# A change to a kernel

A Trainium2 kernel in Tile. Each change is traced through the code before it is run; then its result is given, and at the end why.

## The inputs

From the reference program:

~~~python
D_MODEL = 1024
BATCH = 1
SEQ = 512
DEPTH = 2
HEAD_DIM = 64
ROPE_THETA = 10000.0
NORM_EPS = 1e-6
NEG = -1e30
BRANCH_W = D_MODEL // 2
N_BRANCH = 4
NSA_HEADS = BRANCH_W // HEAD_DIM
NSA_KV = 2
NSA_R = NSA_HEADS // NSA_KV
CMP_LEN = 32
CMP_STRIDE = 16
CMP_HIDDEN = 256
SEL_LEN = 64
SEL_TOPK = 16
NSA_WINDOW = 512
SEL_Q_CHUNK = 32
FORCE_BONUS = 1e3
SWA_HEADS = BRANCH_W // HEAD_DIM
SWA_KV = 2
SWA_R = SWA_HEADS // SWA_KV
SWA_WINDOW = 128
Q_BLOCK = 128
CONV_CH = BRANCH_W
CONV_WIDTH = 31
POOL_CH = BRANCH_W
POOL_WINDOWS = (2, 4, 8, 16)
POOL_GROUPS = 4
POOL_GROUP_CH = POOL_CH // POOL_GROUPS
D_FF = ((8 * D_MODEL // 3) + 127) // 128 * 128
FFN_CONV_WIDTH = 3
IN_SIZES = (
    NSA_HEADS * HEAD_DIM,
    3 * 2 * NSA_KV * HEAD_DIM,
    3 * NSA_HEADS,
    SWA_HEADS * HEAD_DIM,
    2 * SWA_KV * HEAD_DIM,
    2 * CONV_CH,
    POOL_CH,
)
IN_COLS = sum(IN_SIZES)
kernel_name = "hybrid_nsa_conformer_pool_swa_block"
_drawn_inputs = setup_inputs
def setup_inputs(seed: int = 0) -> dict:
    key = jax.random.key(seed)
    ks = jax.random.split(key, 24)
    f32 = jnp.float32
    L = DEPTH
    def nrm(k, shape, scale):
        return jax.random.normal(k, shape, f32) * scale
    return {
        "x": nrm(ks[0], (BATCH, SEQ, D_MODEL), 1.0),
        "norm_mix_pre": 1.0 + nrm(ks[1], (L, D_MODEL), 0.05),
        "norm_mix_post": 1.0 + nrm(ks[2], (L, D_MODEL), 0.05),
        "norm_ffn_pre": 1.0 + nrm(ks[3], (L, D_MODEL), 0.05),
        "norm_ffn_post": 1.0 + nrm(ks[4], (L, D_MODEL), 0.05),
        "w_in": nrm(ks[5], (L, D_MODEL, IN_COLS), D_MODEL ** -0.5),
        "nsa_cmp_pos": nrm(ks[6], (L, 2, CMP_LEN, HEAD_DIM), 0.1),
        "nsa_cmp_w1": nrm(ks[7], (L, 2, CMP_LEN * HEAD_DIM, CMP_HIDDEN), (CMP_LEN * HEAD_DIM) ** -0.5),
        "nsa_cmp_w2": nrm(ks[8], (L, 2, CMP_HIDDEN, HEAD_DIM), CMP_HIDDEN ** -0.5),
        "swa_sinks": nrm(ks[9], (L, SWA_HEADS), 0.5),
        "conv_w": nrm(ks[10], (L, CONV_WIDTH, CONV_CH), CONV_WIDTH ** -0.5),
        "conv_b": nrm(ks[11], (L, CONV_CH), 0.01),
        "conv_ln_g": 1.0 + nrm(ks[12], (L, CONV_CH), 0.05),
        "conv_ln_b": nrm(ks[13], (L, CONV_CH), 0.01),
        "pool_w": nrm(ks[14], (L, POOL_GROUPS, POOL_GROUP_CH, POOL_GROUP_CH), POOL_GROUP_CH ** -0.5),
        "pool_scale": 1.0 + nrm(ks[15], (L, POOL_CH), 0.1),
        "w_branch": nrm(ks[16], (L, N_BRANCH, BRANCH_W, D_MODEL), BRANCH_W ** -0.5),
        "w_gate": nrm(ks[17], (L, D_MODEL, N_BRANCH * D_MODEL), D_MODEL ** -0.5),
        "w_o": nrm(ks[18], (L, D_MODEL, D_MODEL), D_MODEL ** -0.5),
        "ffn_w_up": nrm(ks[19], (L, D_MODEL, 2 * D_FF), D_MODEL ** -0.5),
        "ffn_conv_w": nrm(ks[20], (L, FFN_CONV_WIDTH, 2 * D_FF), FFN_CONV_WIDTH ** -0.5),
        "ffn_conv_b": nrm(ks[21], (L, 2 * D_FF), 0.01),
        "ffn_w_down": nrm(ks[22], (L, D_FF, D_MODEL), D_FF ** -0.5),
    }
def setup_inputs(seed=0):
    import zlib
    import numpy as np
    out = dict(_drawn_inputs(seed))
    spreads = {}
    factors = {'swa_sinks': 7.055, 'conv_b': 4.637, 'conv_ln_b': 8.0, 'ffn_conv_b': 4.932}
    for name, (base, spread) in spreads.items():
        noise = np.random.default_rng([zlib.crc32(name.encode()), seed]).standard_normal(out[name].shape)
        drawn = base * np.exp(spread * noise) if base else spread * noise
        out[name] = jnp.asarray(drawn.astype(out[name].dtype))
    for name, factor in factors.items():
        out[name] = (out[name] * factor).astype(out[name].dtype)
    return out
~~~

## The kernel

This version passes the check below. Parts that the changes do not touch are left out, as marked.

~~~python
from collections import deque
from contextlib import ExitStack
import numpy as np
import concourse.bass as bass
import concourse.tile as tile
from concourse import mybir
F32 = mybir.dt.float32
F32R = mybir.dt.float32r
AF = mybir.ActivationFunctionType
ALU = mybir.AluOpType
AX = mybir.AxisListType
PSUM = bass.MemoryType.PSUM
DRAM = bass.MemoryType.DRAM
L = 2
D = 1024
S = 512
DFF = 2816
NP_ = DFF // 128
EPS = 1e-6
BIG = 1e30
C_GELU = 0.7978845608028654
O_AKV = 512
O_AG = 1280
O_DQ = 1304
O_DKV = 1816
O_B = 2072
O_C = 3096
WMAX = 1024
def unit_width(k):
    return {"vt": 816, "w2": 640, "pw": 512, "up": 512}.get(k[0], 1024)
P_CW, P_CB, P_LG, P_LB, P_PS, P_FW, P_FB, P_POS, P_SK = 0, 124, 128, 132, 136, 140, 272, 316, 348
NPRM = 356
C_COS, C_SIN, C_CM, C_DM, C_CMP, C_RM, C_PT, C_BD, C_ID = 0, 512, 1024, 1536, 1792, 1920, 1924, 1988, 1992
NCST = 2120
NG = 60
NRAW = 3
NSPL = 4
MANUAL = {mybir.EngineType.SP}
LT = 3
SCA = 2
SCD = 3
F_C = 2.5
F_T = 2.8
F_V = 1.6
Y_X = 2.0
Y_G = 6.0
Y_R = 3.0
Y_K = 6.0
T_R = 1.0
T_K = 3.0
T_A = 5.5
T_Q = 3.0
T_C = 5.0
W_LO = 0.22
SLACK = 0.9
SLACK0 = 0.6
SLACK2 = 1.5
MAXB = 1.5
H_2 = 1.0
H_T = 3.0
class Null:
    def __getattr__(self, n):
        return self
    def __call__(self, *a, **k):
        return self
    def __getitem__(self, i):
        return self
    def __enter__(self):
        return self
    def __exit__(self, *a):
        return False
def build(tc, x, wts, prm, gains, cst, out, order=None):
    nc = tc.nc
    recording = order is None
    order = [] if recording else order
    V, A, G, T, SP = nc.vector, nc.scalar, nc.gpsimd, nc.tensor, nc.sync
    with ExitStack() as ctx:
        pool = lambda name, bufs, **k: ctx.enter_context(tc.tile_pool(name=name, bufs=bufs, **k))
        pc = pool("cst", 1)
        pw = pool("w", 1)
        pg = pool("g", 1)
        ps_ = pool("ps", 1, space=PSUM)
        pd = pool("dr", 1, space=DRAM)
        ctx.enter_context(tc.manual_schedule(engines=MANUAL))
        uid = [0]
        def nm(s):
            uid[0] += 1
            return f"{s}{uid[0]}"
        def slot(w=512, dt=F32, name="g"):
            return pg.tile([128, w], dt, tag="g", bufs=NG, name=nm(name))
        def small(w=8, name="sm"):
            return pg.tile([128, w], F32, tag="sm", bufs=32, name=nm(name))
        def bank(name="ps"):
            return ps_.tile([128, 512], F32, tag="ps", bufs=8, name=nm(name))
        def f(t):
            return t.bitcast(F32)
        def dram(src, offset, ap):
            return src if recording else bass.AP(tensor=src.tensor, offset=src.offset + offset, ap=ap)
        offs = []
        o = 0
        for _, k in order:
            offs.append(o)
            o += 128 * unit_width(k)
        pos = {"dma": 0, "spl": 0, "use": 0}
        raw, parts = {}, {}
        def w_early(i):
            if recording:
                return
            raw[i] = [slot(name="br") for _ in range(2)]
            for h in range(2):
                SP.dma_start(raw[i][h], dram(wts, offs[i] + h * 512, [[1024, 128], [1, 512]]))
        def w_dma():
            while pos["dma"] < len(order) and sum(not isinstance(r, list) for r in raw.values()) < NRAW:
                i = pos["dma"]
                w = unit_width(order[i][1])
                if i not in raw:
                    raw[i] = pw.tile([128, WMAX], F32, tag="raw", bufs=NRAW, name=nm("raw"))
                    SP.dma_start(raw[i][:, :w], dram(wts, offs[i], [[w, 128], [1, w]]))
                pos["dma"] += 1
        def w_split(q, roomy=False):
            if recording:
                return
            while pos["spl"] <= min(q, len(order) - 1):
                i = pos["spl"]
                w_dma()
                w = unit_width(order[i][1])
                r = raw.pop(i)
                if roomy:
                    hs, ls = [], []
                    for c in range(0, w, 512):
                        n = min(512, w - c)
                        hi, lo = slot(dt=F32R, name="bh"), slot(dt=F32R, name="bl")
                        src = r[c // 512] if isinstance(r, list) else r[:, c:c + n]
                        A.activation(hi[:, :n], src, AF.Copy)
                        V.tensor_tensor(lo[:, :n], src, f(hi[:, :n]), op=ALU.subtract)
                        hs.append(hi)
                        ls.append(lo)
                    parts[i] = (hs, ls)
                else:
                    hi = pw.tile([128, WMAX], F32R, tag="whi", bufs=NSPL, name=nm("whi"))
                    lo = pw.tile([128, WMAX], F32R, tag="wlo", bufs=NSPL, name=nm("wlo"))
                    for c, s in ((0, r[0]), (512, r[1])) if isinstance(r, list) else ((0, r[:, :w]),):
                        n = 512 if isinstance(r, list) else w
                        A.activation(hi[:, c:c + n], s, AF.Copy)
                        V.tensor_tensor(lo[:, c:c + n], s, f(hi[:, c:c + n]), op=ALU.subtract)
                    parts[i] = (hi, lo)
                pos["spl"] += 1
                w_dma()
        def w_ahead(n=NSPL - 1):
            w_split(pos["use"] - 1 + n)
        def w_get(l, key):
            if recording:
                order.append((l, key))
                return nc, nc
            assert order[pos["use"]] == (l, key), (order[pos["use"]], key)
            w_split(pos["use"])
            p = parts.pop(pos["use"])
            pos["use"] += 1
            return p
        def wc(w, c, n=128):
            if isinstance(w, list):
                return w[c // 512][:, c % 512:c % 512 + n]
            return w[:, c:c + n]
        bg = deque()
        clk = {"pe": 0.0, "dve": 0.0, "slack": SLACK}
        def pe(us):
            clk["pe"] += us
        def dve(us):
            clk["dve"] = max(clk["dve"], clk["pe"]) + us
        def behind():
            return clk["dve"] - clk["pe"]
        due = []
        def later(us, fn):
            due.append([us, fn])
            due.sort(key=lambda e: e[0])
        def flush():
            while due:
                due.pop(0)[1]()
        def pump(us):
            for e in due:
                e[0] -= us
            while due and due[0][0] <= 0.0:
                due.pop(0)[1]()
            pe(us)
            dve(W_LO * us)
            while bg and behind() < clk["slack"]:
                bg.popleft()()
        MM = 0.2133
        def mm(o, lhsT, rhs, start, stop, **kw):
            T.matmul(o, lhsT=lhsT, rhs=rhs, start=start, stop=stop, **kw)
        def t_group(ps, l, key, hi, lo):
            w, wl = w_get(l, key)
            n = len(hi)
            for kt in range(n):
                c = kt * 128
                mm(ps, wc(w, c), hi[kt], kt == 0, False)
                mm(ps, wc(w, c), lo[kt], False, False)
                mm(ps, wc(wl, c), hi[kt], False, kt == n - 1)
                if kt == n // 2:
                    w_ahead()
                if kt % 2 == 1:
                    pump(6 * MM)
                    yield 6 * MM
        def proj(ps, l, key):
            return t_group(ps, l, key, [hT_hi[:, k, :] for k in range(8)], [hT_lo[:, k, :] for k in range(8)])
        def run(g):
            for _ in g:
                pass
        def hilo(src, scale=1.0, name="hl"):
            dve(0.62)
            hi = slot(dt=F32R, name=name + "h")
            lo = slot(dt=F32R, name=name + "l")
            if scale == 1.0:
                A.activation(hi, src, AF.Copy)
                V.tensor_tensor(lo, src, f(hi), op=ALU.subtract)
            else:
                A.activation(hi, src, AF.Copy, scale=scale)
                V.scalar_tensor_tensor(lo, src, scale, f(hi), op0=ALU.mult, op1=ALU.subtract)
            return hi, lo
        def load_gain(l, j):
            r = []
            for h in range(2):
                g = slot(name="gain")
                SP.dma_start(g, dram(gains, (l * 4 + j) * D + h * 512, [[0, 128], [1, 512]]))
                r.append(g)
            return r
        def load_x(src, t):
            hs = []
            for h in range(2):
                s = slot(name="xr")
                SP.dma_start(s, src[t * 128:(t + 1) * 128, h * 512:(h + 1) * 512])
                hs.append(s)
            return hs
        def rstd(a0, a1):
            v = small()
            V.tensor_scalar(v[:, 0:1], a0, EPS, a1, op0=ALU.add, op1=ALU.add)
            G.tensor_tensor(v[:, 1:2], v[:, 0:1], mhalf[:, 0:1], op=ALU.pow)
            return v[:, 1:2]
        def sumsq(src):
            j = slot(name="junk")
            a = small()
            A.activation(j, src, AF.Square, scale=1.0 / 32.0, accum_out=a[:, 0:1])
            return a[:, 0:1]
        class PreNorm:
            def __init__(self, gain):
                self.gain, self.sq, self.r, self.y = gain, {}, {}, {}
            def square(self, t, xs):
                self.sq[t] = (xs, [sumsq(xs[h]) for h in range(2)])
            def root(self, t):
                self.r[t] = rstd(*self.sq[t][1])
            def scale(self, t):
                xs = self.sq.pop(t)[0]
                self.y[t] = []
                for h in range(2):
                    o = slot(name="yn")
                    V.scalar_tensor_tensor(o, xs[h], self.r[t], self.gain[h], op0=ALU.mult, op1=ALU.mult)
                    self.y[t].append(o)
            def turn(self, *ts):
                bs = {}
                for t in ts:
                    y = self.y.pop(t)
                    for h in range(2):
                        bs[t, h] = bank("tr")
                        for k in range(4):
                            T.transpose(bs[t, h][:, k * 128:k * 128 + 128], y[h][:, k * 128:k * 128 + 128], ident)
                        bv = bs[t, h].rearrange("p (k t) -> p k t", k=4)
                        A.activation(hT_hi[:, h * 4:h * 4 + 4, t * 128:t * 128 + 128], bv, AF.Copy)
                for h in range(2):
                    for t in ts:
                        r = slice(h * 4, h * 4 + 4), slice(t * 128, t * 128 + 128)
                        bv = bs[t, h].rearrange("p (k t) -> p k t", k=4)
                        V.tensor_tensor(hT_lo[:, r[0], r[1]], bv, f(hT_hi[:, r[0], r[1]]), op=ALU.subtract)
        region = ExitStack()
        def in_order(*engines):
            region.enter_context(tc.manual_schedule(engines=set(engines)))
        E_A, E_V, E_T = mybir.EngineType.Activation, mybir.EngineType.DVE, mybir.EngineType.PE
        def head(l, keys, hooks):
            ws = [w_get(l, k) for k in keys]
            banks = [bank("hd") for _ in keys]
            for p in range(2):
                q = slice(p * 256, p * 256 + 256)
                for m, (w, wl) in enumerate(ws):
                    for kt in range(8):
                        c = kt * 128
                        mm(banks[m][:, q], wc(w, c), hT_hi[:, kt, q], kt == 0, False)
                        mm(banks[m][:, q], wc(wl, c), hT_hi[:, kt, q], False, False)
                    for kt in range(8):
                        mm(banks[m][:, q], wc(w, kt * 128), hT_lo[:, kt, q], False, kt == 7)
                        if kt == 0:
                            hooks.get(p * len(keys) + m + 0.5, lambda: None)()
                    hooks.get(p * len(keys) + m + 1.0, lambda: None)()
                    if p == 1 or m >= 2:
                        w_ahead()
            region.close()
            return banks
        def boundary(l, name, act, nu, gp, gn, xsrc, store):
            last = gn is None
            TAIL = 4
            gpost = load_gain(l, gp)
            pre, yg, xn, r = {}, {}, {}, {}
            def one(hf, t, u, w, wl, k):
                kt = 2 * u + k
                hi, lo = act[kt]
                c = k * 512
                q = slice(t * 128, t * 128 + 128)
                mm(banks[t], hi[:, q], wc(w, c, 512), kt == 0, False)
                mm(banks[t], hi[:, q], wc(wl, c, 512), False, False)
                mm(banks[t], lo[:, q], wc(w, c, 512), False, kt == 2 * nu - 1)
            def w_tail():
                q = pos["use"] + TAIL - 1
                w_split(q - 1)
                w_split(q if last else q + 1, True)
            banks = [bank("tk") for _ in range(4)]
            for u in range(nu):
                w, wl = w_get(l, (name, 0, u))
                if u < nu - 1:
                    for k in range(2):
                        for t in range(4):
                            one(0, t, u, w, wl, k)
                        if k == 0:
                            w_ahead()
                else:
                    for t in range(4):
                        for k in range(2):
                            one(0, t, u, w, wl, k)
                        if t == 1:
                            w_ahead()
                            if nu == TAIL:
                                w_tail()
                        a = sumsq(banks[t])
                        o = slot(name="yg")
                        V.tensor_tensor(o, banks[t], gpost[0], op=ALU.mult)
                        pre[t] = (o, a)
            xres = {t: load_x(xsrc, t) for t in range(2)}
            pn = None if last else PreNorm(load_gain(*gn))
            banks = [bank("tk") for _ in range(4)]
            for u in range(nu - TAIL):
                w, wl = w_get(l, (name, 1, u))
                for k in range(2):
                    for t in range(4):
                        one(1, t, u, w, wl, k)
# ... lines 342 to 349 left out
            def a(t):
                s = sumsq(banks[t])
                o = slot(name="yg")
                V.tensor_tensor(o, banks[t], gpost[1], op=ALU.mult)
                yg[t] = (pre[t][0], o)
                r[t] = rstd(pre[t][1], s)
            def b(t):
                xn[t] = []
                for h in range(2):
                    o = slot(name="xn")
                    V.scalar_tensor_tensor(o, yg[t][h], r[t], xres[t][h], op0=ALU.mult, op1=ALU.add)
                    SP.dma_start(store[t * 128:(t + 1) * 128, h * 512:(h + 1) * 512], o)
                    xn[t].append(o)
                if t < 2:
                    xres[t + 2] = load_x(xsrc, t + 2)
                if not last:
                    pn.square(t, xn.pop(t))
            def some(t, units):
                for u, (w, wl) in units:
                    for k in range(2):
                        one(1, t, u, w, wl, k)
# ... lines 371 to 387 left out
        ident = pc.tile([128, 128], F32, name="ident")
        cs = pc.tile([128, NCST - 128], F32, name="cs")
# ... lines 390 to 397 left out
        mhalf = pc.tile([128, 16], F32, name="mhalf")
        G.memset(mhalf, -0.5)
        hT_hi = pc.tile([128, 8, 512], F32R, name="hT_hi")
        hT_lo = pc.tile([128, 8, 512], F32R, name="hT_lo")
        scr = {}
        for l in range(L):
            scr[l, 0] = pd.tile([S, D], F32, name=f"scr{l}a")
            if l < L - 1:
                scr[l, 1] = pd.tile([S, D], F32, name=f"scr{l}b")
        def load_prm(l):
            t = pc.tile([128, NPRM + 8], F32, tag="prm", bufs=1, name=nm("prm"))
            SP.dma_start(t[:, :NPRM], prm[l])
            return t
# ... lines 411 to 425 left out
        def stack(dst, row, src, srow):
            G.dma_start(f(dst[row:row + 32, :]), f(src[srow:srow + 32, :]))
        def stack_q(r1, r2, h):
            q = slot(dt=F32R, name="Q")
            for i, s in enumerate((r1[0], r2[0], r1[1], r2[1])):
                stack(q, 32 * i, s, 32 * h)
            return q
        def stack_k(r1, r2, p):
            ks = []
            for part in range(2):
                k = slot(dt=F32R, name="K")
                for i in range(2):
                    stack(k, 64 * i, r1[part], p)
                    stack(k, 64 * i + 32, r2[part], p)
                ks.append(k)
            return ks
        hooks = {}
        for l in range(L):
# ... lines 444 to 489 left out
            def stack_a(r, bi, g):
                K[bi, g] = stack_k(*r, (bi * 2 + g) * 32)
                done.add(("ka", bi, g))
# ... lines 493 to 513 left out
                def put(h):
                    Q[name, g][h] = stack_q(*r, h)
                    done.add((name, g, h))
# ... lines 517 to 519 left out
            X = {(kv, jq): slot(dt=F32R, name="X") for kv in range(2) for jq in range(4)}
# ... lines 521 to 668 left out
                def parts_():
                    uC[i] = hilo(p)
                    done.add(("c", i))
                later(T_C, parts_)
            def c_mix():
                w, wl = w_get(l, ("pw",))
                for i in range(4):
                    b = bank()
# ... lines 677 to 710 left out
                def first():
                    dve(0.35)
                    acc[i] = slot(name="acc")
                    V.tensor_scalar(acc[i], ct[i], w[:, 30:31], None, op0=ALU.mult)
                def tap(k):
                    dve(0.66)
                    V.scalar_tensor_tensor(acc[i][:, k:], ct[i][:, :512 - k], w[:, 30 - k:31 - k], acc[i][:, k:],
                                           op0=ALU.mult, op1=ALU.add)
                def fin():
                    dve(0.4)
                    del ct[i]
                    V.tensor_scalar(acc[i], acc[i], 0.5, pr[:, P_CB + i:P_CB + i + 1], op0=ALU.mult, op1=ALU.add)
                    done.add(("conv", i))
                bg.extend([first] + [lambda k=k: tap(k) for k in range(1, 31)] + [fin])
            def b_proj(i):
                pa = bank()
                yield from proj(pa, l, ("b", i))
                pg_ = bank()
                yield from proj(pg_, l, ("b", 4 + i))
                dve(0.66)
                th = slot(name="bth")
                A.activation(th, pg_, AF.Tanh, scale=0.5)
                ct[i] = slot(name="ct")
                V.scalar_tensor_tensor(ct[i], th, 1.0, pa, op0=ALU.add, op1=ALU.mult)
                conv_ops(i)
# ... lines 736 to 765 left out
            def kd_proj():
# ... lines 767 to 777 left out
                def parts_():
                    dve(1.24)
                    for r in (r1, r2):
                        hi, lo = slot(dt=F32R, name="kh"), slot(dt=F32R, name="kl")
                        A.activation(hi[0:64, :], r, AF.Copy)
                        V.tensor_tensor(lo[0:64, :], r, f(hi[0:64, :]), op=ALU.subtract)
                        hl.append((hi, lo))
                def put(g):
                    K[2, g] = stack_k(hl[0], hl[1], 32 * g)
                    done.add(("kd", g))
# ... lines 788 to 791 left out
            def cmp_scores(g):
# ... lines 793 to 807 left out
                p3 = p.rearrange("p (m n) -> p m n", n=32)
                mx, sm = small(16, "cmx"), small(16, "csm")
                V.tensor_tensor(p4, b.rearrange("p (t h n) -> p t h n", t=4, h=4),
                                cmpm[:, :, None, :].to_broadcast([128, 4, 4, 32]), op=ALU.add)
                V.tensor_reduce(mx, p3, AX.X, ALU.min)
                V.tensor_tensor(p3, p3, mx[:, :, None].to_broadcast([128, 16, 32]), op=ALU.subtract)
                later(1.0, lambda: A.activation(p, p, AF.Exp, scale=-1.0))
                pcT[g] = p, sm
            def cmp_norm(g):
                flush()
                dve(1.5)
                p, sm = pcT[g]
                p3 = p.rearrange("p (m n) -> p m n", n=32)
                V.tensor_reduce(sm, p3, AX.X, ALU.add)
                V.reciprocal(sm, sm)
                V.tensor_tensor(sm.rearrange("p (t h) -> p t h", t=4), sm.rearrange("p (t h) -> p t h", t=4),
                                gav[:, :, g * 4:g * 4 + 4], op=ALU.mult)
                V.tensor_tensor(p3, p3, sm[:, :, None].to_broadcast([128, 16, 32]), op=ALU.mult)
                pcT[g] = p
            def cmp_trans(g):
                pe(0.43)
                b = bank("cmpT")
                for t in range(4):
                    q = slice(t * 128, t * 128 + 128)
                    T.transpose(b[:, q], pcT[g][:, q], ident)
                pcT[g] = hilo(b, name="pcT")
            sm_state = {}
            def scale_p(p, r, on_act):
                if on_act:
                    A.activation(p, p, AF.Copy, scale=r)
                else:
                    V.tensor_scalar(p, p, r, None, op0=ALU.mult)
            def scores(u):
# ... lines 841 to 843 left out
                k1, k2 = K[br - 1, g]
                mn, sm = small(), small()
                pe(1.2)
                dve(1.8)
                b1, b2, b3 = bank("sC"), bank("sB"), bank("sA")
                p1, p2, p3 = slot(name="P"), slot(name="P"), slot(name="P")
                P = {3: p3, 2: p2[:, 0:384], 0: p2[:, 384:512], 1: p1[:, 0:256]}
                B = {3: b3, 2: b2[:, 0:384], 0: b2[:, 384:512], 1: b1[:, 0:256]}
                for i in (1, 2, 0, 3):
                    W = 128 * (i + 1)
# ... lines 854 to 856 left out
                for i in (1, 2, 0, 3):
                    V.tensor_tensor_reduce(P[i], B[i], cm[:, 384 - 128 * i:512], 1.0, 3e38, ALU.add, ALU.min,
                                           mn[:, i:i + 1])
                    A.activation(P[i], P[i], AF.Exp, bias=mn[:, i:i + 1], scale=-1.0, accum_out=sm[:, i:i + 1])
                sm_state[u] = P, sm
            def norm_p(u):
                dve(0.9)
                br, h = u
                P, sm = sm_state[u]
                V.reciprocal(sm[:, 0:4], sm[:, 0:4])
                V.tensor_tensor(sm[:, 0:4], sm[:, 0:4], gav[:, :, br * 8 + h], op=ALU.mult)
                for i in (3, 1, 2, 0):
                    scale_p(P[i], sm[:, i:i + 1], i >= SCA)
                sm_state[u] = P
            def trans(u):
                P = sm_state[u]
# ... lines 873 to 875 left out
                B = {0: ba, 1: bb[:, 0:384], 3: bb[:, 384:512], 2: bc[:, 0:256]}
# ... lines 877 to 888 left out
                def join():
                    dve(0.65)
                    tmp = slot(name="ot")
                    A.activation(tmp[0:64, :], b[64:128, :], AF.Copy)
                    k = n, h // 2
                    if h % 2 == 0:
                        ob[k] = slot(name="ob")
                    V.tensor_tensor(ob[k][(h % 2) * 64:(h % 2) * 64 + 64, :], b[0:64, :], tmp[0:64, :], op=ALU.add)
                def parts_():
                    O[n, h // 2] = hilo(ob.pop((n, h // 2)), name="oA")
                    if h == 7:
                        done.add(flag)
# ... lines 901 to 903 left out
            def vtile(br, g, j):
                return Vt[br][j // 2][:, j % 2, g, :]
            def pv(u):
                br, h = u
                g = h // 4
                PT = sm_state.pop(u)
# ... lines 910 to 924 left out
            def d_scores(u):
# ... lines 926 to 928 left out
                k1, k2 = K[2, g]
                mn, sm = small(), small()
                pA, pB = slot(name="P"), slot(name="P")
                pe(0.85)
                dve(1.4)
                bA, bB = bank("sA"), bank("sB")
                P, B = {}, {}
# ... lines 936 to 944 left out
                for i in range(4):
                    V.tensor_tensor_reduce(P[i], B[i], dm[:, (128 if i == 0 else 0):256], 1.0, nsink[:, h:h + 1],
                                           ALU.add, ALU.min, mn[:, i:i + 1])
                    A.activation(P[i], P[i], AF.Exp, bias=mn[:, i:i + 1], scale=-1.0, accum_out=sm[:, i:i + 1])
                es = small()
                A.activation(es[:, 0:4], mn[:, 0:4], AF.Exp, bias=pr[:, P_SK + h:P_SK + h + 1])
                sm_state[u] = P, sm, es
            def d_norm_p(u):
                dve(0.8)
                P, sm, es = sm_state[u]
                V.tensor_tensor(sm[:, 0:4], sm[:, 0:4], es[:, 0:4], op=ALU.add)
                V.reciprocal(sm[:, 0:4], sm[:, 0:4])
                for i in range(4):
                    scale_p(P[i], sm[:, i:i + 1], i >= SCD)
                sm_state[u] = P
            def d_trans(u):
                P = sm_state[u]
# ... lines 962 to 976 left out
            def d_pv(u):
                h = u[1]
                g = h // 4
                PT = sm_state.pop(u)
                b = bank("o")
                for j in range(4):
                    vs = vtile(2, g, j)
                    o = b[:, j * 128:min(512, j * 128 + 256)]
                    mm(o, vs, PT[j][0], j == 0, False, skip_group_check=True)
                    mm(o, vs, PT[j][1], False, j == 3, skip_group_check=True)
                pe(0.75)
                combine(3, h, b, "D")
            SC = {"cmp": lambda u: cmp_scores(u[1]), "d": d_scores}
            TR = {"cmp": lambda u: cmp_trans(u[1]), "d": d_trans}
            PV = {"cmp": lambda u: None, "d": d_pv}
            NP = {"cmp": lambda u: cmp_norm(u[1]), "d": d_norm_p}
# ... lines 993 to 1128 left out
def _tables():
# ... lines 1130 to 1135 left out
    c[:, C_COS:C_COS + 512] = np.tile(np.cos(ang).T, (4, 1))
    c[:, C_SIN:C_SIN + 512] = np.tile(np.sin(ang).T, (4, 1))
# ... lines 1138 to 1152 left out
def _pack(inp, order):
    r = np.arange
    w_in, w_gate, w_br = inp["w_in"], inp["w_gate"], inp["w_branch"]
    def kt(w):
        k, n = w.shape
        return w.reshape(k // 128, 128, n).transpose(1, 0, 2).reshape(128, -1)
    def akv(b, kv, g, lo, n):
        return O_AKV + ((b * 2 + kv) * 2 + g) * 64 + lo + r(n)
    cat = np.concatenate
    def unit(l, k):
        W = w_in[l]
# ... lines 1164 to 1168 left out
        if n in ("KA", "KB"):
            lo = 0 if n == "KA" else 32
            return kt(W[:, cat([akv(b, 0, g, lo, 32) for b in (1, 2) for g in (0, 1)])])
        if n in ("qa", "qd"):
            base = 0 if n == "qa" else O_DQ
# ... lines 1174 to 1183 left out
        if n == "vt":
            cols = cat([akv(1, 1, 0, 0, 128), akv(2, 1, 0, 0, 128), O_DKV + 128 + r(128), O_AG + r(24)])
            return kt(W[k[1] * 256:k[1] * 256 + 256][:, cols])
        if n == "pw":
            return inp["pool_w"][l].transpose(1, 0, 2).reshape(128, 512)
        if n == "c":
# ... lines 1190 to 1221 left out
def kernel(**inputs):
# ... lines 1223 to 1231 left out
    args = {n: nc.dram_tensor(n, a.shape, F32, kind="ExternalInput").ap() for n, a in arrays.items()}
    o = nc.dram_tensor("out_0_dram", (S, D), F32, kind="ExternalOutput").ap()
    with tile.TileContext(nc, schedule_with_timeline_sim=True) as tc:
        build(tc, out=o, order=order, **args)
    r = run_bass_kernel_spmd(nc, [arrays], core_ids=[0])
    return r.results[0]["out_0_dram"].reshape(1, S, D)
~~~

## The check

Each version is built for the chip and then run in the instruction-level simulator with its race detector on. The run must end, and the outputs must be finite and agree with the reference within bounds. A version can fail by a data race, a semaphore race, a deadlock, NaN or inf, wrong values, a read of memory that it has not written, or a refusal by the build. The simulator fills memory that was never written with NaN and refuses most reads of bytes that still belong to an earlier tile. Tile gives a tile its slot at its first write; tiles of one tag take their slots in the order in which the code first writes them, while other ready work may be reordered; a deadlock over slots is found when the kernel is built.

## Change 1, to the kernel above

~~~diff
--- before.py
+++ after.py
@@ -89,7 +89,7 @@
         def slot(w=512, dt=F32, name="g"):
             return pg.tile([128, w], dt, tag="g", bufs=NG, name=nm(name))
         def small(w=8, name="sm"):
-            return pg.tile([128, w], F32, tag="sm", bufs=32, name=nm(name))
+            return pg.tile([128, w], F32, tag="sm", bufs=26, name=nm(name))
         def bank(name="ps"):
             return ps_.tile([128, 512], F32, tag="ps", bufs=8, name=nm(name))
         def f(t):
@@ -137,8 +137,8 @@
                         ls.append(lo)
                     parts[i] = (hs, ls)
                 else:
-                    hi = pw.tile([128, WMAX], F32R, tag="whi", bufs=NSPL, name=nm("whi"))
-                    lo = pw.tile([128, WMAX], F32R, tag="wlo", bufs=NSPL, name=nm("wlo"))
+                    hi = pw.tile([128, WMAX + 4], F32R, tag="whi", bufs=NSPL, name=nm("whi"))
+                    lo = pw.tile([128, WMAX + 4], F32R, tag="wlo", bufs=NSPL, name=nm("wlo"))
                     for c, s in ((0, r[0]), (512, r[1])) if isinstance(r, list) else ((0, r[:, :w]),):
                         n = 512 if isinstance(r, list) else w
                         A.activation(hi[:, c:c + n], s, AF.Copy)
~~~

### Trace

1. Hunk 1: `small()` keeps its [128, w] F32 tiles and tag "sm", and drops from 32 slots to 26. Hunk 2: the `whi` and `wlo` tiles in the non-roomy branch of `w_split` grow from [128, 1024] to [128, 1028] F32R; `NSPL` = 4 slots per tag stays, and so do the slices `hi[:, c:c + n]`. No PSUM bank, explicit semaphore or DMA is touched.

2. Does space still hold? A tag's slot is its largest tile. `small(16, "cmx")` is the widest printed, 16 × 4 = 64 bytes, so six fewer slots free 384 bytes per partition. A wide weight slot goes from 4096 to 4112 bytes; padded to a multiple of 32 it is 4128. Two tags × 4 slots × 32 = 256 bytes more. Net is 128 bytes less; without padding it is 128 more against 384 less. The passing version's total is not exceeded.

3. Does any read reach the new columns 1024..1027, which nobody writes? Writes: with a list source, c = 0 and 512 with n = 512, ending at 1024; otherwise c = 0, n = w, at most 1024. The printed matmul reads of these tiles go through `wc`: `w[:, c:c + n]`. In `t_group` c runs 0, 128, ..., 896 for n = 8, so the last ends at 1024. In `one`, c = k * 512 with k in 0, 1 and n = 512, ending at 1024. In `head`, the last c is 896. All stop at 1024, so the four columns stay padding.

4. Does the new row length alter an address or an operand rule? Slices take dim 0 as one row of 1028 elements and step 1 within it. The Trainium skill asks that an operand start at a multiple of its element size and that dim 0 step exactly one row. 4128 and 4112 are multiples of 4, and the row step follows the tile's shape. The DMA writes `raw`, still WMAX wide, so `r[:, :w]` and the source match. Contraction size, stationary width 128 and moving width 512 or 256 are unchanged.

5. Could a whole-tile view of w break on 1028? The printed uses slice first. `vt`, `w2` and `pw` units are narrower than the tile, so their users must already choose columns; the bodies of `c_mix`, `v_proj` and `compress` are partly left out and are not guessed at.

6. Can 26 "sm" slots deadlock? A block needs a first write whose slot waits on a tile with an access in the same instruction or later in code. So the count is of tiles live in code order. First trip, `boundary`, first half: `sumsq(banks[t])` makes one tile for each of t = 0..3, held in `pre`: 4 live.

7. Second half: `a(t)` makes s and the `rstd` tile v. That `rstd` is the last reader of `pre[t][1]` and s; v lives until `b(t)`. `pn.square` makes two per t, `root` makes one and is their last reader, and `scale` is the last reader of that one. Even with nothing released across all four t, the total is 4 + 4 + 4 + 8 + 4 = 24, below 26. The order of these calls is partly left out, but no order exceeds 24 from this function.

8. Attention: `scores` makes mn and sm per unit, and sm is last read in `norm_p`. `d_scores` makes mn, sm and es; `d_norm_p` reads sm and es last. mn ends at the Exp calls. `cmp_scores` makes mx and sm, two per g, so four for both groups; sm ends in `cmp_norm`. Filling 26 with sliding-window units needs more than eight scored and not yet normalised. Each such unit also holds pA and pB, and its pipeline of scores, norm, transpose and PV is a short one by the SC, NP, TR, PV tables. The driver `step` and `main_gen` are partly left out.

9. Could a layer-long holder narrow it? `nsink` is indexed by h up to 7 and might come from `small`; its allocation is not printed. One such tile gives 24 + 1 = 25 at the extreme of step 7, still within 26. `gav` has 24 columns for each of four t and cannot be a `small(16)` tile; `mhalf` comes from `pc`.

10. Does earlier reuse expose a race? A reused slot's first write waits for all accessors of its previous tile, with semaphores made by Tile. DVE, ACT and GpSimd accesses such as the `pow` in `rstd` are seen as ordinary tile accesses. Fewer slots only bring that wait sooner.

11. Weighing: space shrinks, new columns are never read, and printed live counts stay at or below 24 or 25. The riskiest point is the "sm" slot wait in `boundary`, closed by `V.tensor_scalar(v[:, 0:1], a0, EPS, a1, op0=ALU.add, op1=ALU.add)`, the last read of both sums. Unseen users of `small` leave a modest deadlock risk. The forecast is a pass.

Verdict before the run: it passes the check (chance of passing: 88 in 100).

### Result

The version passed the check. It also gave the right result on a Trainium2 chip.

## Why change 1 passed

A near version was refused by the build:

~~~text
ValueError: Not enough space for pool "g" with 121.875 kb per partition, max_allocated=0 in MemoryType.SB. There was 121.8125 kb per partition left
  Pool allocated at kernel.py:78
  line 1235, in kernel: build(tc, out=o, order=order, **args)
  line 77, in build: with ExitStack() as ctx:
~~~

From that version to this one:

~~~diff
--- before.py
+++ after.py
@@ -90,5 +90,5 @@
             return pg.tile([128, w], dt, tag="g", bufs=NG, name=nm(name))
         def small(w=8, name="sm"):
-            return pg.tile([128, w], F32, tag="sm", bufs=30, name=nm(name))
+            return pg.tile([128, w], F32, tag="sm", bufs=26, name=nm(name))
         def bank(name="ps"):
             return ps_.tile([128, 512], F32, tag="ps", bufs=8, name=nm(name))
~~~

The easiest place to break was SBUF space. The message fixes the numbers: 121.875 KiB is 124800 bytes. That equals 60 × 2048 (`NG` slots of 512 F32) plus 30 × 64, which leaves 64 bytes per "sm" slot, set by `small(16, "cmx")`. 121.8125 KiB, or 124736 bytes, was left, so 30 slots missed by 64 bytes.

The line `tag="sm", bufs=26` brings the pool to 122880 + 1664 = 124544 bytes, which fits with 192 to spare.

The rule comes from the message: a pool must fit in what the earlier pools leave. The second hunk makes the limit bind. `WMAX + 4` on eight slots costs 256 bytes when 4112 is padded to 4128. The padded figure is an inference: the earlier kernel needed 122880 + 32 × 64 = 124928 bytes and built, and a growth of only 128 bytes would have left it just 124864. With 256 it had 124992, a margin of 64. The wide tiles with `bufs=32` are not run; the sum is 192 over.

The extra columns stay unread in the printed uses: `w[:, c:c + n]` ends at 1024. The pass shows that 26 "sm" slots suffice for this code order.

The trace in hindsight. The forecast was right. Step 2 decided it: 384 bytes freed against 256 added, so the total falls by 128. Its 64-byte slot is confirmed by 124800 − 122880 = 1920 = 30 × 64. It compared with the passing total and could not form the margin, which the near version's message shows to be 192 bytes.

Steps 5, 7, 8 and 9 rested partly on left-out lines: users of the narrow units, the call order in `boundary`, the attention driver, and the allocations of `nsink` and `gav`. The result settles the doubt over a slot deadlock, and the message shows that no "sm" tile is wider than 64 bytes.

To carry over. When a change widens tiles in one pool and cuts buffers in another, multiply each change by its slot count with padding and compare the two. Then count the live tiles of the reduced tag in code order.
